# Two-mixer transformer block: convolution, local and stick-breaking attention, feed-forwards, gated embedding

A Trainium2 kernel in raw Bass, and a series of changes to it. Each change is traced through the code, then its result is given.

The kernel keeps the residual X in SBUF and streams 196 weight units through two slots; the sync engine loads each unit and a splitting pass makes a high and a low float32r part. The tensor engine multiplies these by split activations such as INH and INL into pairs of PSUM banks and raises unit_done for each unit. The vector engine evacuates most banks and raises bank_free, while the scalar engine computes squares, exponentials, first guesses of the norm scales and high parts. Shared work buffers such as TA, TB, SQ and the banks of PS are reused through every phase. Counting semaphores, waited on by absolute counts, are all that orders one engine after another.

## The inputs

The reference program's inputs, by name, type and shape:

~~~text
x: float32 [1, 1024, 1024]
norm1_g: float32 [1, 1024]
w_in: float32 [1, 1024, 2560]
q_norm_g: float32 [1, 64]
k_norm_g: float32 [1, 64]
rpb: float32 [1, 8, 15, 31]
dw_kernel: float32 [1, 31, 512]
dw_bias: float32 [1, 512]
conv_ln_g: float32 [1, 512]
conv_ln_b: float32 [1, 512]
w_out: float32 [1, 1024, 1024]
norm2_g: float32 [1, 1024]
w_gate: float32 [1, 1024, 2816]
w_up: float32 [1, 1024, 2816]
w_down: float32 [1, 2816, 1024]
p_2: float32 [1, 1, 1024, 256]
g_mix_pre_2: float32 [1, 1024]
w_in_2: float32 [1, 1024, 2048]
w_pool_2: float32 [1, 4, 128, 128]
pool_scale_2: float32 [1, 512]
g_sb_2: float32 [1, 512]
w_out_2: float32 [1, 1024, 1024]
g_mix_post_2: float32 [1, 1024]
g_mlp_pre_2: float32 [1, 1024]
w_up_2: float32 [1, 1024, 4096]
w_down_2: float32 [1, 4096, 1024]
g_mlp_post_2: float32 [1, 1024]
w_ple_gate_2: float32 [1, 1024, 1024]
w_ple_proj_2: float32 [1, 256, 1024]
g_ple_2: float32 [1, 1024]
~~~

## The kernel

This version passes the check below. Parts that the changes do not touch are left out, as marked.

~~~python
import concourse.bass as bass
from concourse import mybir
from contextlib import ExitStack
T = 1024
D = 1024
P = 128
KD = D // P
H2 = T // 2
EPS = 1e-6
GRID_W, ROWS, NA_ROWS, NA_COLS = 64, 16, 8, 16
HEADS, DH = 8, 64
TAPS = 31
PADT = TAPS // 2
FF1, FF2 = 2816, 4096
G = 4
NG1, TAIL = FF1 // P // G, FF1 // P % G
NG2 = FF2 // P // G
MASKED = -1.0e30
WINDOWS = (2, 4, 8, 16)
U_GLU = 0
U_QKV = U_GLU + 8
U_OUT = U_QKV + 12
U_FF = U_OUT + 8
U_TAIL = U_FF + NG1 * 3 * G
U_POOL = U_TAIL + 2 * TAIL + 4
U_QKV2 = U_POOL + 4
U_OUT2 = U_QKV2 + 12
U_MLP = U_OUT2 + 8
U_PLEP = U_MLP + NG2 * 2 * G
U_PLEG = U_PLEP + 4
U_END = U_PLEG + 8
class Chain:
    def __init__(self, eng, sem):
        self.eng, self.sem, self.base, self.local, self.i, self.per = eng, sem, 0, 0, None, 0
    def __call__(self, ins):
        ins.then_inc(self.sem, 1)
        self.local += 1
        return self.local
    def wait(self, mark=None):
        mark = self.local if mark is None else mark
        value = self.base + mark
        self.eng.wait_ge(self.sem, value if self.i is None else self.i * self.per + value)
    def enter(self, i, per):
        self.base, self.local, self.i, self.per = self.base + self.local, 0, i, per
    def leave(self, turns):
        assert self.local == self.per, (self.local, self.per)
        self.base, self.local, self.i = self.base + turns * self.per, 0, None
def key_rows(rp):
    first = [min(max(r - NA_ROWS // 2, 0), ROWS - NA_ROWS) for r in (2 * rp, 2 * rp + 1)]
    return first[0], first[1] + NA_ROWS - first[0]
def sb_tiles():
    out = []
    for h in range(2):
        for half in range(2):
            for b in range(4 * half + 3, -1, -1):
                lo = max(0, b * P - half * H2)
                out.append((h, half, b, lo, H2 - lo))
    return out
GAINS = (("norm1", 8), ("norm2", 8), ("g_mix_pre", 8), ("g_mix_post", 8), ("g_mlp_pre", 8),
         ("g_mlp_post", 8), ("g_ple", 8), ("q_g", 1), ("k_g", 1), ("dw_bias", 4), ("ln_g", 4),
         ("ln_b", 4), ("pool_scale", 4), ("g_sb", 4))
def up32(n):
    return -(-n // 32) * 32
def gains_at():
    at, out = 0, {}
    for name, n in GAINS:
        out[name] = at
        at += n
    return out
def program(nc, x, w_glu, w_qkv, w_out, w_ff, w_ffd, w_tail, w_taild, gains, taps, rpb,
            p_t, w_in2, w_pool, w_out2, w_mlp, w_mlpd, w_plep, w_pleg, out):
    f32, f32r = mybir.dt.float32, mybir.dt.float32r
    ALU, ACT = mybir.AluOpType, mybir.ActivationFunctionType
    ctx = ExitStack()
    with ctx:
        base = 16512
        def at(name, shape, offset, dt=f32):
            return nc.alloc_sbuf_tensor_at(name, shape, dt, offset=base + offset)
        def sem(name):
            return ctx.enter_context(nc.semaphore(name))
        KB32 = 4 * KD * T
        X = at("residual", [P, KD, T], 0)
        INH = at("input_hi", [P, KD, T], KB32, f32r)
        INL = at("input_lo", [P, KD, T], 2 * KB32, f32r)
# ... lines 85 to 87 left out
        RAW = at("weight_raw", [P, 2, 1024], W0)
        WH = at("weight_hi", [P, 2, 1024], W0 + 8192, f32r)
        WL = at("weight_lo", [P, 2, 1024], W0 + 16384, f32r)
        S0 = W0 + 24576
        RS = at("token_scale", [P, T], S0)
        SQ = at("squares", [P, T], S0 + 4096)
        TA = at("work_a", [P, T], S0 + 8192)
        TB = at("work_b", [P, T], S0 + 12288)
        TC = at("work_c", [P, T], S0 + 16384)
        C0 = S0 + 20480
        IDENT = at("identity", [P, P], C0)
        MEAN = at("mean_all", [P, P], C0 + 512)
        MEANH = at("mean_head", [P, P], C0 + 1024)
        NGAIN = gains.shape[1]
        GN = at("gains_sb", [P, NGAIN], C0 + 1536)
        TP = at("taps_sb", [P, 4, TAPS], C0 + 1536 + up32(4 * NGAIN))
        C1 = C0 + 1536 + up32(4 * NGAIN) + up32(16 * TAPS)
        EPSC = at("eps_col", [P, 2], C1)
        ZERO = at("zero_col", [P, 1], C1 + 64)
        GS = at("qk_gain", [P, 2], C1 + 32)
        UP = at("glu_padded", [P, 4, T + 2 * PADT], 0)
        UW = 4 * (T + 2 * PADT)
        U4 = up32(4 * UW)
        BT = [at(f"bias_table{i}", [P, 16, GRID_W], U4 + 4096 * i) for i in range(2)]
        BI = at("bias_inner", [P, 9, GRID_W], U4 + 8192)
        SB = [at(f"scores{i}", [P, 9 * GRID_W], U4 + 8192 + 2304 * (i + 1)) for i in range(2)]
        ST = at("softmax_stats", [P, 3, 16], U4 + 8192 + 3 * 2304)
        OC = [at(f"attn_out{c}", [P, T], up32(c * UW)) for c in range(4)]
        QH, QL, KH, KL = (at(n, [P, T], QK0 + 4096 * i, f32r)
                          for i, n in enumerate(("q_hi", "q_lo", "k_hi", "k_lo")))
        V = at("v_tokens", [P, 8, P], QK0 + 16384)
        PT = [at(f"probs_t{i}", [P, 5, P], QK0 + 20480 + 2560 * i) for i in range(2)]
        Y = at("conv_out", [P, 4, T], R2)
        NEG = at("masked_tile", [P, T], R2 + 16384)
        LT = [at(f"ln_work{c}", [P, T], R2 + 16384 + 4096 * c) for c in range(4)]
        HH = at("hidden_hi", [P, G, T], R2, f32r)
        HL = at("hidden_lo", [P, G, T], R2 + 16384, f32r)
        UB = at("pool_u", [P, 4, T], R2)
        OB = [at(f"sb_out{c}", [P, T], QK0 + 16384 + 4096 * c) for c in range(4)]
        V2 = at("v2_tokens", [P, 8, P], R2 + 16384)
        NTRI = at("minus_tri", [P, P], R2 + 20480)
        NONE = at("minus_ones", [P, P], R2 + 20992)
        NMASK = at("diag_masked", [P, P], R2 + 21504)
        KEEP = at("diag_keep", [P, P], R2 + 22016)
        WP = at("w_pool_sb", [P, 4, P], R2 + 22528)
        EX = [at(f"sb_e{i}", [P, H2], R2 + 24576 + 2048 * i) for i in range(2)]
        SP_ = [at(f"sb_softplus{i}", [P, H2], R2 + 28672 + 2048 * i) for i in range(2)]
        RUN = [at(f"sb_running{i}", [P, H2], o) for i, o in enumerate((S0 + 4096, R2 + 22528))]
        AW = [at("sb_weights0", [P, H2], S0 + 6144), TA[:, 0:H2]]
        MM = at("branch_out", [P, KD, T], QK0)
        PPH = at("ple_in_hi", [P, 2, T], 2 * KB32, f32r)
        PPL = at("ple_in_lo", [P, 2, T], 2 * KB32 + 8192, f32r)
        GL = at("gate_lo", [P, KD, T], QK0, f32r)
        EMB = at("embedding", [P, KD, T], KB32)
        GT = at("gate_out", [P, KD, T], R2)
        PPF = at("ple_in", [P, 2, T], 2 * KB32 + 16384)
        PS = ctx.enter_context(nc.psum_tensor("ps", [P, 8, H2], f32))
        def bank(b, n=2):
            return PS[:, b:b + n, :].rearrange("p b t -> p (b t)")
        names = """w_loaded0 w_loaded1 w_hi w_split unit_done bank_free consts_ready gains_in x_in0 x_in1 x_in2 x_in3
            split_hi split_lo sq_ready sq_added mean_done ln_exp scale_ready
# ... lines 149 to 162 left out
        def g(name, k=0):
            return GN[:, g_of[name] + k:g_of[name] + k + 1]
        BD = nc.dram_tensor("bias_tables", [HEADS, P, 16 * GRID_W], f32).ap()
        N_TABLE_DMAS = 2 * (HEADS + NA_COLS - 1)
        @block.sync
        def _(sp):
            def load_unit(u, slot, src, width=1024):
                if not isinstance(u, int) or u >= 2:
                    sp.wait_ge(s["w_split"], u - 1)
                sp.dma_start(RAW[:, slot, 0:width], src).then_inc(s[f"w_loaded{slot}"], 16)
            def load_units(u0, w, n, width=1024):
                with sp.Fori(0, n // 2) as i:
                    for slot in range(2):
                        load_unit(i * 2 + u0 + slot, slot, w[bass.ds(i * 2 + slot, 1), :, :]
                                  .rearrange("u p n -> (u p) n"), width)
# ... lines 178 to 197 left out
            for j in range(2):
                load_unit(U_OUT + j, j % 2, w_out[j])
            sp.wait_ge(s["mix_lo"], 8)
            for k in range(4):
                sp.dma_start(X[:, 2 * k:2 * k + 2, :], x[:, 2 * k:2 * k + 2, :]).then_inc(s[f"x_in{k}"], 16)
# ... lines 203 to 215 left out
            for j in range(16):
                load_unit(U_POOL + j, j % 2, w_in2[j])
                if j == 1:
                    sp.wait_ge(s["unit_done"], U_POOL)
                    sp.dma_start(WP[:], w_pool).then_inc(s["pool_w_in"], 16)
            load_units(U_OUT2, w_out2, 8)
# ... lines 222 to 265 left out
            def splits(u0, n, width=1024):
                with pool.Fori(0, n // 2) as i:
                    for slot in range(2):
                        split(i * 2 + (u0 + slot), slot, i * 16 + 8 * u0 + 16, width)
# ... lines 270 to 294 left out
            def add_square(k):
                pool.wait_ge(s["sq_ready"], 6 * KD + k + 1)
                pool.wait_ge(s["sq_added"], 6 * KD + k)
                pool_.tensor_tensor(SQ[:], (TA, TB)[k % 2][:], SQ[:] if k else ZERO[:].to_broadcast([P, T]),
                                    ALU.add).then_inc(s["sq_added"], 1)
# ... lines 300 to 308 left out
        def _(pe):
            mm = nc.tensor.matmul
            def unit(u, slot, b, kc=8, nc_=1, inh=INH, inl=INL, k_ready=None):
                pe.wait_ge(s["w_split"], u + 1)
                for k in range(kc):
                    if k_ready:
                        k_ready(k)
                    last = chunk(slot, b, k, kc, nc_, inh, inl)
                last.then_inc(s["unit_done"], 1)
            def chunk(slot, b, k, kc=8, nc_=1, inh=INH, inl=INL):
                n = P * nc_
# ... lines 320 to 327 left out
                return last
            def first_two(u, k_ready, inh=INH, inl=INL):
                order = [(j, k) for k in range(6) for j in range(2)] + [(0, 6), (0, 7), (1, 6), (1, 7)]
                for j, k in order:
                    if k == 0:
                        pe.wait_ge(s["w_split"], u + j + 1)
                    if j == 0:
                        k_ready(k)
                    last = chunk(j, 2 * j, k, inh=inh, inl=inl)
                    if k == KD - 1:
                        last.then_inc(s["unit_done"], 1)
            def mean(mat, src, b, signal):
                for h in range(2):
                    last = mm(PS[:, b + h, :], mat[:], src[:, h * H2:(h + 1) * H2], start=True, stop=True)
                last.then_inc(s[signal], 1)
            def inputs(hi0, lo0):
                def ready(k):
                    pe.wait_ge(s["split_hi"], hi0 + k + 1)
                    pe.wait_ge(s["split_lo"], lo0 + k + 1)
                return ready
            pe.wait_ge(s["consts_ready"], 1)
            first_two(0, inputs(0, 0))
            for u in range(2, 8):
                if u == 2:
                    pe.wait_ge(s["sq_added"], KD)
                    mean(MEAN, SQ, 6, "mean_done")
                if u == 3:
# ... lines 355 to 358 left out
            for c in range(4):
# ... lines 360 to 368 left out
                def head_sum(j):
                    def at_chunk(k):
                        if k == 3 - 2 * j:
                            pe.wait_ge(s["qk_sq"], 2 * c + j + 1)
                            if c == 3 and j:
                                pe.wait_ge(s["ln_cent"], 4)
                            if c and j:
                                pe.wait_ge(s["attn_out_done"], c)
                            elif c:
                                pe.wait_ge(s["pt_sb"], 16 * c)
                            mean(MEANH, (SQ, TC)[j], 4 + 2 * j, "norm_sum")
                    return at_chunk
                if c == 0:
                    pe.wait_ge(s["bank_free"], 6)
                unit(u + 1, (u + 1) % 2, 2 * ((u + 1) % 2), k_ready=head_sum(0))
                pe.wait_ge(s["bank_free"], u + 1)
                unit(u + 2, u % 2, 2 * (u % 2), k_ready=head_sum(1))
                def scores(n):
                    h, rp = n // 8, n % 8
                    ks, nk = key_rows(rp)
# ... lines 389 to 394 left out
                    for q, k_, step in ((QH, KH, 0), (QH, KL, 1), (QL, KH, 2)):
                        for b, w in ((0, 512), (1, nk * GRID_W - 512)):
                            if w:
                                last = mm(PS[:, 2 + b, 0:w], q[lo:lo + DH, rp * P:(rp + 1) * P],
                                          k_[lo:lo + DH, ks * GRID_W + b * 512:ks * GRID_W + b * 512 + w],
                                          start=(step == 0), stop=(step == 2))
                    last.then_inc(s["scores_done"], 1)
                def turn(n):
                    _, nk = key_rows(n % 8)
# ... lines 404 to 408 left out
                    for b in range(5 if nk == 9 else 4):
                        w = P if b < 4 else GRID_W
                        last = nc.tensor.transpose(PS[0:w, 4 + b // 4, (b % 4) * P:(b % 4 + 1) * P],
                                                   SB[n % 2][:, b * P:b * P + w], IDENT[:])
                    last.then_inc(s["pt_done"], 1)
                def values(n):
                    h, rp = n // 8, n % 8
# ... lines 416 to 418 left out
                    for b in range(nb):
                        w = P if b < 4 else GRID_W
                        last = mm(PS[DH * h:DH * (h + 1), 6 + rp // 4, (rp % 4) * P:(rp % 4 + 1) * P],
                                  V[0:w, ks // 2 + b, DH * h:DH * (h + 1)], PT[n % 2][0:w, b, :],
                                  start=(b == 0), stop=(b == nb - 1), skip_group_check=True)
                    last.then_inc(s["pv_done"], 1)
                pe.wait_ge(s["bank_free"], u + 3)
                scores(0)
                if c:
                    pe.wait_ge(s["attn_out_done"], c)
                for b in range(8):
                    last = nc.tensor.transpose(PS[:, 6 + b // 4, (b % 4) * P:(b % 4 + 1) * P],
                                               TC[:, b * P:(b + 1) * P], IDENT[:])
                last.then_inc(s["v_tr"], 1)
                if c == 3:
                    pe.wait_ge(s["ln_ssq"], 3)
# ... lines 435 to 442 left out
            for j in range(8):
# ... lines 444 to 452 left out
                else:
                    pe.wait_ge(s["aux_free"], 1)
                def mix_ready(k):
                    pe.wait_ge(s["mix_hi"], k + 1)
                    pe.wait_ge(s["mix_lo"], k + 1)
                unit(u, j % 2, 2 * (j % 4), k_ready=mix_ready if j == 0 else None)
            def scale_sum(squares):
                pe.wait_ge(s["sq_added"], squares)
                mean(MEAN, SQ, 6, "mean_done")
            def scale_left(n):
                pe.wait_ge(s["scale_ready"], n)
            def ff_group(i, u0, n_h, up, split0, first=False, ready=None, scale=0):
                for j in range(2 if first else 0, up * n_h):
                    u = i * (up * G + G) + (u0 + j)
                    if first and j == 2:
                        pe.wait_ge(s["bank_free"], u0 - 2)
                        first_two(u0, ready)
                        pe.wait_ge(s["bank_free"], u0)
                        scale_sum(scale * KD)
                    if j < 4:
                        if not first:
                            pe.wait_ge(s["bank_free"], u - j + (-1 if j < 2 else 0))
                    else:
                        pe.wait_ge(s["bank_free"], u - 3)
                    if first and j == 3:
                        scale_left(scale)
                    unit(u, j % 2, 2 * (j % 4))
                for m in range(4):
                    u = i * (up * G + G) + (u0 + up * n_h + m)
                    if up * n_h >= 4 and m < 2:
                        pe.wait_ge(s["bank_free"], u - m - (2 if m == 0 else 0))
                    else:
                        pe.wait_ge(s["bank_free"], u - 1)
                    def hidden(k):
                        pe.wait_ge(s["ff_hi"], i * n_h + (split0 + k + 1))
                        pe.wait_ge(s["ff_lo"], i * n_h + (split0 + k + 1))
                    unit(u, m % 2, 4 * (m % 2), kc=n_h, nc_=2, inh=HH, inl=HL,
                         k_ready=hidden if m == 0 else None)
# ... lines 491 to 493 left out
            ff_group(0, U_TAIL, TAIL, 2, NG1 * G)
            pe.wait_ge(s["bank_free"], U_POOL - 1)
            first_two(U_POOL, inputs(2 * KD, 2 * KD))
            pe.wait_ge(s["bank_free"], U_POOL)
            scale_sum(3 * KD)
            for j in range(2, 4):
                if j == 3:
                    scale_left(3)
                unit(U_POOL + j, j % 2, 2 * (j % 4))
            pe.wait_ge(s["pool_w_in"], 16)
            def pool_product(j):
                pe.wait_ge(s["pool_d"], j + 1)
                b = 4 + 2 * (j % 2)
                for h in range(2):
                    last = mm(PS[:, b + h, :], WP[:, j, :], UB[:, j, h * H2:(h + 1) * H2], start=True, stop=True)
                last.then_inc(s["pool_y"], 1)
            pe.wait_ge(s["sb_const"], 1)
            tile = 0
            for c in range(4):
                u = U_QKV2 + 3 * c
                pe.wait_ge(s["bank_free"], u - 1)
                if c:
                    pe.wait_ge(s["sb_exp"], tile)
                for j in range(3):
                    pe.wait_ge(s["bank_free"], u + j - 1)
                    unit(u + j, (u + j) % 2, 2 * ((u + j) % 2))
                    if c == 0 and j < 2:
                        pe.wait_ge(s["bank_free"], U_QKV2)
                        for m in (2 * j, 2 * j + 1):
                            if j:
                                pe.wait_ge(s["pool_done"], m - 1)
                            pool_product(m)
                pe.wait_ge(s["bank_free"], u + 3)
                if c == 0:
                    pe.wait_ge(s["pool_done"], 4)
                if c:
                    pe.wait_ge(s["sb_on"], c)
                for b in range(8):
                    last = nc.tensor.transpose(PS[:, 4 + b // 4, (b % 4) * P:(b % 4 + 1) * P],
                                               TC[:, b * P:(b + 1) * P], IDENT[:])
                last.then_inc(s["v2_tr"], 1)
                pe.wait_ge(s["q2_hi"], 2 * c + 2)
                pe.wait_ge(s["q2_lo"], 2 * c + 2)
                pe.wait_ge(s["bank_free"], u + 3)
                tiles = sb_tiles()
                def z_tile(n):
                    h, half, b, lo, w = tiles[n]
                    r = DH * h
                    if n >= 4:
                        pe.wait_ge(s["sb_exp"], c * len(tiles) + n - 3)
                    for q, k_, step in ((QH, KH, 0), (QL, KH, 1), (QH, KL, 2)):
                        last = mm(PS[:, n % 4, lo:], k_[r:r + DH, b * P:(b + 1) * P],
                                  q[r:r + DH, half * H2 + lo:(half + 1) * H2],
                                  start=(step == 0), stop=(step == 2), skip_group_check=True)
                    last.then_inc(s["sb_z"], 1)
                def cum_tile(n):
                    h, half, b, lo, w = tiles[n]
# ... lines 551 to 558 left out
                    mm(PS[:, n % 4, lo:], NTRI[:], SP_[n % 2][:, lo:], start=False, stop=True,
                       skip_group_check=True).then_inc(s["sb_cum"], 1)
                def pv_tile(n):
                    h, half, b, lo, w = tiles[n]
                    pe.wait_ge(s["sb_exp"], c * len(tiles) + n + 1)
                    if n == 0:
                        pe.wait_ge(s["v2_ready"], c + 1)
                        if c:
                            pe.wait_ge(s["sb_on"], c)
                    mm(PS[DH * h:DH * (h + 1), 6 + half, lo:], V2[:, b, DH * h:DH * (h + 1)],
                       AW[n % 2][:, lo:], start=(b == 4 * half + 3), stop=(b == 0),
                       skip_group_check=True).then_inc(s["sb_pv"], 1)
                z_tile(0)
                z_tile(1)
                for n in range(len(tiles)):
                    if n + 2 < len(tiles):
                        z_tile(n + 2)
                    cum_tile(n)
                    if n:
                        pv_tile(n - 1)
                pv_tile(len(tiles) - 1)
                tile += len(tiles)
                if c < 3:
                    pe.wait_ge(s["sb_osq"], c + 1)
                    mean(MEANH, TA, 4, "sb_osum")
            def mix_ready(k):
                if k == 2:
                    pe.wait_ge(s["sb_osq"], 4)
                    mean(MEANH, TA, 4, "sb_osum")
                pe.wait_ge(s["mix_hi"], 8 + k + 1)
                pe.wait_ge(s["mix_lo"], 8 + k + 1)
            pe.wait_ge(s["sb_exp"], tile)
            first_two(U_OUT2, mix_ready)
            for j in range(2, 8):
                u = U_OUT2 + j
                if j >= 4:
                    pe.wait_ge(s["bank_free"], u - 3)
                elif j == 2:
                    pe.wait_ge(s["sb_on"], 4)
                unit(u, j % 2, 2 * (j % 4))
            pe.wait_ge(s["bank_free"], U_MLP)
            scale_sum(4 * KD)
            ff_group(0, U_MLP, G, 1, NG1 * G + TAIL, first=True, ready=inputs(3 * KD, 3 * KD), scale=5)
            with pe.Fori(1, NG2) as i:
                ff_group(i, U_MLP, G, 1, NG1 * G + TAIL)
            for m in range(4):
# ... lines 605 to 612 left out
                def p_ready(k):
                    pe.wait_ge(s["ple_hi"], k + 1)
                    pe.wait_ge(s["ple_lo"], k + 1)
# ... lines 616 to 627 left out
        def _(act):
# ... lines 629 to 632 left out
            def square(src, dst):
                n = sq_count[0]
                if n >= 2:
                    act.wait_ge(s["sq_added"], n - 1)
                act_.activation(dst, src, ACT.Square).then_inc(s["sq_ready"], 1)
                sq_count[0] += 1
            def first_guess(ps, dst, wait, value, signal, scale=1.0):
                act.wait_ge(s[wait], value)
                act_.preload_act_table_set(lnexp)
                chain(act_.activation(dst, ps, ACT.Ln, bias=EPSC[:, 0:1], scale=scale))
                chain.wait()
                act_.activation(dst, dst, ACT.Exp, scale=-0.5).then_inc(s[signal], 1)
            def hi(k, src, gain):
                act_.activation(INH[:, k, :], src, ACT.Identity, scale=gain).then_inc(s["split_hi"], 1)
            act.wait_ge(s["gains_in"], 32)
            act.wait_ge(s["consts_ready"], 1)
# ... lines 649 to 681 left out
            MIX = [Y[:, c, :] for c in range(4)] + [OC[c][:] for c in range(4)]
            def mix_hi(k, src):
                copy(INH[:, k, :], src).then_inc(s["mix_hi"], 1)
            for c in range(4):
                def head_square(j):
                    act.wait_ge(s["bank_free"], U_QKV + 3 * c + j + 1)
                    if j and c:
                        act.wait_ge(s["v_tr"], c)
                    act_.activation((SQ, TC)[j][:], (TA, TB)[j][:], ACT.Square).then_inc(s["qk_sq"], 1)
                def head_hi(j):
                    act.wait_ge(s["qk_scaled"], 2 * c + j + 1)
                    if j == 0 and c:
                        act.wait_ge(s["scores_done"], 16 * c)
                    copy((QH, KH)[j][:], (TA, TB)[j][:]).then_inc(s["qk_hi"], 1)
# ... lines 696 to 709 left out
                for n in range(16):
                    _, nk = key_rows(n % 8)
                    w = nk * GRID_W
                    def exps(m):
                        wm = key_rows(m % 8)[1] * GRID_W
                        act.wait_ge(s["scores_max"], 16 * c + m + 1)
                        act_.activation(SB[m % 2][:, 0:wm], SB[m % 2][:, 0:wm], ACT.Exp, scale=-1.0,
                                        bias=ST[:, 0, m:m + 1], accum_out=ST[:, 1, m:m + 1])\
                            .then_inc(s["probs_done"], 1)
# ... lines 719 to 729 left out
                    if c == 3 and 8 <= n < 15:
                        if n == 8:
                            act.wait_ge(s["unit_done"], U_OUT)
                            act.wait_ge(s["ln_silu"], 4)
                        mix_hi(n - 8, MIX[n - 8])
# ... lines 735 to 746 left out
            for k in range(KD):
                if k < KD - 1:
                    act.wait_ge(s["bank_free"], U_OUT + k + 1)
                    square(X[:, k, :], (TA, TB)[k % 2][:])
            act.wait_ge(s["unit_done"], U_FF)
            for k in range(KD):
                if k == 2:
# ... lines 754 to 757 left out
            def ff_hi(i, u0, n_h, up, h0):
                for n in range(n_h):
                    act.wait_ge(s["bank_free"], i * (up * G + G) + (u0 + up * n + 1))
                    if up == 2:
                        act_.activation(TB[:], TA[:], ACT.Silu).then_inc(s["ff_silu"], 1)
                    else:
                        act_.activation(TB[:], TA[:], ACT.Square).then_inc(s["ff_silu"], 1)
                    if up == 2:
                        act.wait_ge(s["ff_h"], i * n_h + (h0 + n + 1))
                        src = TC
                    else:
                        act.wait_ge(s["ff_silu"], i * n_h + (h0 + n + 1))
                        src = TB
                    act.wait_ge(s["unit_done"], i * (up * G + G) + u0)
                    copy(HH[:, n, :], src[:]).then_inc(s["ff_hi"], 1)
            with act.Fori(0, NG1) as i:
                ff_hi(i, U_FF, G, 2, 0)
            ff_hi(0, U_TAIL, TAIL, 2, NG1 * G)
            def two_chunks(u0, name):
                for m in range(4):
                    act.wait_ge(s["bank_free"], u0 + m + 1)
                    for k in (2 * m, 2 * m + 1):
                        hi(k, X[:, k, :], g(name, k))
                    for k in (2 * m, 2 * m + 1):
                        square(X[:, k, :], (TA, TB)[k % 2][:])
            two_chunks(U_TAIL + 2 * TAIL, "g_mix_pre")
            first_guess(bank(6), RS[:], "mean_done", 3, "ln_exp")
            act_.preload_act_table_set(lnexp)
            MIX2 = [UB[:, c, :] for c in range(4)] + [OB[c][:] for c in range(4)]
            tiles = sb_tiles()
            for c in range(4):
                for j in range(2):
                    act.wait_ge(s["bank_free"], U_QKV2 + 3 * c + j + 1)
                    if c:
                        act.wait_ge(s["sb_z"], c * len(tiles))
                    copy((QH, KH)[j][:], (TA, TB)[j][:]).then_inc(s["q2_hi"], 1)
                act.wait_ge(s["v2_tr"], c + 1)
                if c:
                    act.wait_ge(s["sb_pv"], c * len(tiles))
                copy(V2[:, :, :].rearrange("p b d -> p (b d)"), bank(4)).then_inc(s["v2_ready"], 1)
                def lse(n):
# ... lines 799 to 806 left out
                    chain.wait()
                    act_.activation(e, e, ACT.Ln, bias=1.0).then_inc(s["sb_lse"], 1)
                lse(0)
                for n in range(len(tiles)):
                    h, half, b, lo, w = tiles[n]
                    if n + 1 < len(tiles):
                        lse(n + 1)
                    act.wait_ge(s["sb_cum"], c * len(tiles) + n + 1)
                    if n >= 2:
                        act.wait_ge(s["sb_pv"], c * len(tiles) + n - 1)
                    act_.activation(AW[n % 2][:, lo:], PS[:, n % 4, lo:], ACT.Exp).then_inc(s["sb_exp"], 1)
                    if c == 3 and n % 3 == 0 and n < 21:
                        if n == 0:
                            act.wait_ge(s["unit_done"], U_OUT2)
                            act.wait_ge(s["pool_done"], 4)
                            act.wait_ge(s["sb_on"], 3)
                        mix_hi(n // 3, MIX2[n // 3])
                act.wait_ge(s["sb_pv"], (c + 1) * len(tiles))
                chain(copy(OB[c][:], bank(6)))
                chain.wait()
                act_.activation(TA[:], OB[c][:], ACT.Square).then_inc(s["sb_osq"], 1)
                first_guess(bank(4), TB[:], "sb_osum", c + 1, "sb_o0")
            act.wait_ge(s["sb_on"], 4)
            mix_hi(7, OB[3][:])
            for k in range(KD):
                act.wait_ge(s["bank_free"], U_OUT2 + k + 1)
                square(MM[:, k, :], (TA, TB)[k % 2][:])
            first_guess(bank(6), RS[:], "mean_done", 4, "ln_exp")
# ... lines 835 to 848 left out
            def embedding(m):
                act.wait_ge(s["unit_done"], U_PLEP + m + 1)
                chain(copy(EMB[:, 2 * m, :], bank((0, 0, 4, 0)[m])))
                copy(EMB[:, 2 * m + 1, :], bank((2, 2, 6, 2)[m])).then_inc(s["bank_free"], 1)
            embedding(0)
            first_guess(bank(6), RS[:], "mean_done", 6, "ln_exp")
# ... lines 855 to 860 left out
                if k == 0:
                    act.wait_ge(s["bank_free"], U_PLEG)
                    chain.wait()
                square(EMB[:, k, :], (TA, TB)[k % 2][:])
            def gate(k):
                act.wait_ge(s["unit_done"], U_PLEG + k + 1)
                act_.activation(GT[:, k, :], bank(2 * (k % 3)), ACT.Sigmoid).then_inc(s["bank_free"], 1)
            gate(0)
            gate(1)
            first_guess(bank(6), RS[:], "mean_done", 7, "ln_exp")
            for k in range(2, KD):
                gate(k)
        @block.vector
        def _(dve):
            chain = Chain(dve, s["dve_chain"])
            stt, tt, ts = dve_.scalar_tensor_tensor, dve_.tensor_tensor, dve_.tensor_scalar
            added = [0]
            def add_square():
                n = added[0]
                dve.wait_ge(s["sq_ready"], n + 1)
                if n % KD:
                    dve.wait_ge(s["sq_added"], n)
                t = (TA, TB)[n % 2]
                if n % KD == 0:
                    dve_.tensor_copy(SQ[:], t[:]).then_inc(s["sq_added"], 1)
                else:
                    tt(SQ[:], SQ[:], t[:], ALU.add).then_inc(s["sq_added"], 1)
                added[0] += 1
            def refine(ps, y0, scale=1.0):
                chain(stt(ps, ps, EPS / scale, y0, ALU.add, ALU.mult))
                chain.wait()
                chain(stt(ps, ps, -0.5 * scale, y0, ALU.mult, ALU.mult))
                chain.wait()
                return stt(y0, ps, 1.5, y0, ALU.add, ALU.mult)
            def lo(k, src, gain=1.0):
                stt(INL[:, k, :], src, gain, INH[:, k, :].bitcast(f32), ALU.mult, ALU.subtract)\
                    .then_inc(s["split_lo"], 1)
            def scale_from(n):
                dve.wait_ge(s["ln_exp"], n)
                refine(bank(6), RS[:]).then_inc(s["scale_ready"], 1)
                dve.wait_ge(s["scale_ready"], n)
# ... lines 902 to 927 left out
            for c in range(4):
                dve.wait_ge(s["unit_done"], 2 * c + 1)
                if c:
                    dve.wait_ge(s["glu_sig"], c)
                tt(TA[:], bank(4 * (c % 2)), RS[:], ALU.mult).then_inc(s["bank_free"], 1)
                dve.wait_ge(s["bank_free"], 2 * c + 1)
                if c:
                    conv(4 if c == 3 else 6)
                dve.wait_ge(s["unit_done"], 2 * c + 2)
                tt(TC[:], bank(4 * (c % 2) + 2), RS[:], ALU.mult).then_inc(s["bank_free"], 1)
                dve.wait_ge(s["bank_free"], 2 * c + 2)
# ... lines 939 to 942 left out
            MIX = [Y[:, c, :] for c in range(4)] + [OC[c][:] for c in range(4)]
            def mix_lo(k, src, n0):
                dve.wait_ge(s["mix_hi"], n0 + k + 1)
                tt(INL[:, k, :], src, INH[:, k, :].bitcast(f32), ALU.subtract).then_inc(s["mix_lo"], 1)
# ... lines 947 to 950 left out
                def evac(j, t):
                    dve.wait_ge(s["unit_done"], u + j + 1)
                    tt(t[:], bank(2 * ((u + j) % 2)), RS[:], ALU.mult).then_inc(s["bank_free"], 1)
                    dve.wait_ge(s["bank_free"], u + j + 1)
                def head_refine(j):
                    dve.wait_ge(s["qk_y0"], 2 * c + j + 1)
                    chain(refine(bank(4 + 2 * j), (SQ, TC)[j][:]))
                def head_scale(j):
                    t = (TA, TB)[j]
                    chain.wait()
                    stt(t[:], t[:], GS[:, j:j + 1], (SQ, TC)[j][:], ALU.mult, ALU.mult).then_inc(s["qk_scaled"], 1)
                def head_lo(j):
                    dve.wait_ge(s["qk_hi"], 2 * c + j + 1)
                    tt((QL, KL)[j][:], (TA, TB)[j][:], (QH, KH)[j][:].bitcast(f32), ALU.subtract)\
                        .then_inc(s["qk_lo"], 1)
# ... lines 966 to 1047 left out
            scale_from(2)
            def ff_lo(i, u0, n_h, up, h0, target, ff_first=False, after=None, beside=None):
                per = up * G + G
                for n in range(n_h):
                    b = 4 * (n % 2) if up == 2 else 2 * (n % 4)
                    dve.wait_ge(s["unit_done"], i * per + (u0 + up * n + 1))
                    if not (ff_first and n == 0):
                        dve.wait_ge(s["ff_silu"], i * n_h + (h0 + n))
                        dve.wait_ge(s["ff_lo"], i * n_h + (h0 + n))
                    if up == 2:
                        tt(TA[:], bank(b), RS[:], ALU.mult).then_inc(s["bank_free"], 1)
                        dve.wait_ge(s["bank_free"], i * per + (u0 + up * n + 1))
                        dve.wait_ge(s["unit_done"], i * per + (u0 + up * n + 2))
                        tt(TC[:], bank(b + 2), RS[:], ALU.mult).then_inc(s["bank_free"], 1)
                        dve.wait_ge(s["bank_free"], i * per + (u0 + up * n + 2))
                        dve.wait_ge(s["ff_silu"], i * n_h + (h0 + n + 1))
                        tt(TC[:], TC[:], TB[:], ALU.mult).then_inc(s["ff_h"], 1)
                        dve.wait_ge(s["ff_h"], i * n_h + (h0 + n + 1))
                        src = TC
                    else:
                        stt(TA[:], bank(b), 0.0, RS[:], ALU.max, ALU.mult).then_inc(s["bank_free"], 1)
                        dve.wait_ge(s["bank_free"], i * per + (u0 + up * n + 1))
                        dve.wait_ge(s["ff_silu"], i * n_h + (h0 + n + 1))
# ... lines 1071 to 1073 left out
                for m in range(4):
                    dve.wait_ge(s["unit_done"], i * per + (u0 + up * n_h + m + 1))
                    for c in range(2):
                        dst = target[:, 2 * m + c, :]
# ... lines 1078 to 1088 left out
            def tail_lo(m):
                if m:
                    add_square()
                for k in (2 * m, 2 * m + 1):
                    dve.wait_ge(s["split_hi"], 2 * KD + k + 1)
                    lo(k, X[:, k, :], g("g_mix_pre", k))
                add_square()
# ... lines 1096 to 1104 left out
            scale_from(3)
            def pool_in(j):
                dve.wait_ge(s["unit_done"], U_POOL + j + 1)
                tt(UB[:, j, :], bank(2 * (j % 4)), RS[:], ALU.mult).then_inc(s["bank_free"], 1)
                dve.wait_ge(s["bank_free"], U_POOL + j + 1)
            def pooled(j):
                w = WINDOWS[j]
                src, bufs, step = UB[:, j, :], [TA[:], TB[:]], 1
                while step < w:
                    dst = bufs[0]
                    chain(dve_.tensor_copy(dst[:, 0:step], src[:, 0:step]))
                    chain(tt(dst[:, step:], src[:, step:], src[:, 0:T - step], ALU.add))
                    chain.wait()
                    src, bufs, step = dst, bufs[::-1], 2 * step
                for t in range(w - 1):
                    chain(ts(src[:, t:t + 1], src[:, t:t + 1], float(w) / (t + 1), None, ALU.mult))
                chain.wait()
                stt(UB[:, j, :], src, 1.0 / w, UB[:, j, :], ALU.mult, ALU.subtract).then_inc(s["pool_d"], 1)
                dve.wait_ge(s["pool_d"], j + 1)
            def pool_out(j):
                dve.wait_ge(s["pool_y"], j + 1)
                ts(UB[:, j, :], bank(4 + 2 * (j % 2)), g("pool_scale", j), None, ALU.mult).then_inc(s["pool_done"], 1)
            pool_in(0)
            pool_in(1)
            pooled(0)
            pooled(1)
            pool_in(2)
            pooled(2)
            pool_in(3)
            pooled(3)
            MIX2 = [UB[:, c, :] for c in range(4)] + [OB[c][:] for c in range(4)]
            tiles = sb_tiles()
            for c in range(4):
                u = U_QKV2 + 3 * c
                def evac2(j, t):
                    dve.wait_ge(s["unit_done"], u + j + 1)
                    stt(t[:], bank(2 * ((u + j) % 2)), DH ** -0.5 if j == 0 else 1.0, RS[:],
                        ALU.mult, ALU.mult).then_inc(s["bank_free"], 1)
                    dve.wait_ge(s["bank_free"], u + j + 1)
                for j in range(2):
                    evac2(j, (TA, TB)[j])
                    dve.wait_ge(s["q2_hi"], 2 * c + j + 1)
                    tt((QL, KL)[j][:], (TA, TB)[j][:], (QH, KH)[j][:].bitcast(f32), ALU.subtract)\
                        .then_inc(s["q2_lo"], 1)
                    if c == 0:
                        pool_out(2 * j)
                        pool_out(2 * j + 1)
                evac2(2, TC)
                dve.wait_ge(s["q2_lo"], 2 * c + 2)
                for n in range(len(tiles)):
                    h, half, b, l0, w = tiles[n]
                    N = c * len(tiles) + n
                    sp_ = SP_[n % 2]
# ... lines 1158 to 1172 left out
                    if b * P >= half * H2:
                        chain(softplus)
                        chain.wait()
                        softplus = tt(sp_[:, l0:l0 + P], sp_[:, l0:l0 + P], KEEP[:], ALU.mult)
                    softplus.then_inc(s["sb_sp"], 1)
                    dve.wait_ge(s["sb_sp"], N + 1)
                    if c == 3 and n % 3 == 2 and n < 21:
                        mix_lo(n // 3, MIX2[n // 3], 8)
                dve.wait_ge(s["sb_o0"], c + 1)
                chain(refine(bank(4), TB[:]))
                chain.wait()
                stt(OB[c][:], OB[c][:], g("g_sb", c), TB[:], ALU.mult, ALU.mult).then_inc(s["sb_on"], 1)
                dve.wait_ge(s["sb_on"], c + 1)
            mix_lo(7, OB[3][:], 8)
            dve.wait_ge(s["mix_lo"], 16)
            for k in range(KD):
                dve.wait_ge(s["unit_done"], U_OUT2 + k + 1)
                dve_.tensor_copy(MM[:, k, :], bank(2 * (k % 4))).then_inc(s["bank_free"], 1)
                if k:
                    add_square()
# ... lines 1193 to 1232 left out
            for k in range(KD):
                chain(stt(MM[:, k, :], MM[:, k, :], g("g_mlp_post", k), RS[:], ALU.mult, ALU.mult))
                chain.wait()
                tt(X[:, k, :], X[:, k, :], MM[:, k, :], ALU.add).then_inc(s["post_x"], 1)
                dve.wait_ge(s["post_x"], KD + k + 1)
                if k:
                    dve.wait_ge(s["split_hi"], 4 * KD + k)
                    tt(GL[:, k - 1, :], X[:, k - 1, :], INL[:, k - 1, :].bitcast(f32), ALU.subtract)\
                        .then_inc(s["split_lo"], 1)
            dve.wait_ge(s["split_hi"], 5 * KD)
            tt(GL[:, KD - 1, :], X[:, KD - 1, :], INL[:, KD - 1, :].bitcast(f32), ALU.subtract)\
                .then_inc(s["split_lo"], 1)
            scale_from(7)
            for k in range(KD):
                chain(stt(EMB[:, k, :], EMB[:, k, :], g("g_ple", k), RS[:], ALU.mult, ALU.mult))
            chain.wait()
            for k in range(KD):
                dve.wait_ge(s["bank_free"], U_PLEG + k + 1)
                chain(tt(GT[:, k, :], GT[:, k, :], EMB[:, k, :], ALU.mult))
                chain.wait()
                tt(X[:, k, :], X[:, k, :], GT[:, k, :], ALU.add).then_inc(s["ple_out"], 1)
def units(w, k_chunks, cols):
    k, n = w.shape
    w = w.reshape(k // (P * k_chunks), k_chunks, P, n // cols, cols)
    return w.transpose(0, 3, 2, 1, 4).reshape(-1, P, k_chunks * cols)
def columns(*vectors):
    import numpy as np
    return np.concatenate([v.reshape(-1, P).T for v in vectors], axis=1)
def kernel(x, norm1_g, w_in, q_norm_g, k_norm_g, rpb, dw_kernel, dw_bias, conv_ln_g, conv_ln_b, w_out,
# ... lines 1262 to 1267 left out
    def interleave(*ws):
        return np.stack(ws, axis=1).reshape(-1, *ws[0].shape[1:])
    def chunks(a):
        return a.T.reshape(-1, P, T).transpose(1, 0, 2)
# ... lines 1272 to 1301 left out
    for name, a in arrays.items():
        arrays[name] = a = np.ascontiguousarray(a)
        aps[name] = nc.dram_tensor(name, a.shape, mybir.dt.from_np(a.dtype), kind="ExternalInput").ap()
    aps["out"] = nc.dram_tensor("out", (P, KD, T), mybir.dt.float32, kind="ExternalOutput").ap()
# ... lines 1306 to 1310 left out
~~~

## The check

Each version is built for the chip and then run in the instruction-level simulator with its race detector on. The run must end, and the outputs must be finite and agree with the reference within bounds. A version can fail by a data race (a PSUM bank conflict among them), a semaphore race, a deadlock, NaN or inf, wrong values, a read of memory that it has not written, or a refusal by the build. The simulator fills memory that was never written with NaN and refuses most reads of bytes that still belong to an earlier tile.

## Change 1, to the kernel above

~~~diff
--- before.py
+++ after.py
@@ -1183,7 +1183,8 @@
                 chain.wait()
                 stt(OB[c][:], OB[c][:], g("g_sb", c), TB[:], ALU.mult, ALU.mult).then_inc(s["sb_on"], 1)
                 dve.wait_ge(s["sb_on"], c + 1)
-            mix_lo(7, OB[3][:], 8)
+            for k in range(KD):
+                mix_lo(k, UB[:, k, :] if k < 4 else OB[k - 4][:], 8)
             dve.wait_ge(s["mix_lo"], 16)
             for k in range(KD):
                 dve.wait_ge(s["unit_done"], U_OUT2 + k + 1)
@@ -1242,15 +1243,18 @@
             dve.wait_ge(s["split_hi"], 5 * KD)
             tt(GL[:, KD - 1, :], X[:, KD - 1, :], INL[:, KD - 1, :].bitcast(f32), ALU.subtract)\
                 .then_inc(s["split_lo"], 1)
+            for k in range(KD):
+                add_square()
             scale_from(7)
             for k in range(KD):
                 chain(stt(EMB[:, k, :], EMB[:, k, :], g("g_ple", k), RS[:], ALU.mult, ALU.mult))
             chain.wait()
             for k in range(KD):
                 dve.wait_ge(s["bank_free"], U_PLEG + k + 1)
-                chain(tt(GT[:, k, :], GT[:, k, :], EMB[:, k, :], ALU.mult))
+                t = (TA, TB)[k % 2]
+                chain(tt(t[:], t[:], EMB[:, k, :], ALU.mult))
                 chain.wait()
-                tt(X[:, k, :], X[:, k, :], GT[:, k, :], ALU.add).then_inc(s["ple_out"], 1)
+                tt(X[:, k, :], X[:, k, :], t[:], ALU.add).then_inc(s["ple_out"], 1)
 def units(w, k_chunks, cols):
     k, n = w.shape
     w = w.reshape(k // (P * k_chunks), k_chunks, P, n // cols, cols)
~~~

The vector engine now makes all eight calls of mix_lo after the loop over c, adds eight calls of add_square before scale_from(7), and multiplies and adds from TA and TB instead of GT. Two things are to be checked: whether the waits on mix_lo, sb_osum, sb_o0 and sb_on around the last chunk form no cycle, and whether TA and TB hold the output of gate(k) when read.

The line `mix_lo(n // 3, MIX2[n // 3], 8)` is still in the loop. For c = 3 it writes INL chunks 0 to 6 at n = 2, 5, ..., 20 and lifts mix_lo from 8 to 15. mix_ready(0) to mix_ready(6) wait for 9 to 15. mix_ready(2) issues the mean for sb_osum 4; sb_o0 4, sb_on 4 and the new loop follow it. No wait points back, so there is no cycle.

The new loop writes chunks 0 to 6 again, and chunk 7. In `first_two` the reads of chunks 0 and 1 precede that mean, and the Trainium skill's TensorE page states that matmuls complete in program order. The reads of chunk 2 for j = 0 and j = 1 come behind the mean. The second mix_lo(2) waits only for mix_hi 11, reached long before. Nothing orders its write to `INL[:, 2, :]` after those reads, which is a data race.

At the second place gate(k) still writes GT, while TA and TB hold squares of EMB chunks 6 and 7. That fault lies at U_PLEG = 188; the race comes first, at U_OUT2 = 112.

Verdict: it fails with a data race.

Result: the version failed with a data race.

~~~text
RaceCondition: Single-core race (core 0)
WRITE(input_lo_51) without proper synchronization with prior op READ(input_lo_51) which is PE instruction #6907, but this WRITE is only synchronized with PE instructions through #6898.
Prior Instruction I-6893 :  PE Matmult out=[dt.float32@ps_set+1024:[[4096, 128], [1, 512]]] in=[dt.float32r@input_lo_51_set+2048:[[8192, 128], [1, 512]], dt.float32r@weight_hi_53_set+1280:[[2048, 128], [1, 128]]] start_tensor_calc=False stop_tensor_calc=False tile_size=(128, 128) tile_position=(0, 0) 
Current Instruction I-12848 : DVE TensorTensor wait:S[mix_hi]>=11 out=[dt.float32r@input_lo_51_set+2048:[[8192, 128], [1, 1024]]] in=[dt.float32@pool_u_94_set+2048:[[4096, 128], [1, 1024]], dt.float32@input_hi_50_set+2048:[[8192, 128], [1, 1024]]] op=AluOpType.subtract  update:S[mix_lo]++1
~~~

## Change 2, to the kernel above

~~~diff
--- before.py
+++ after.py
@@ -379,7 +379,7 @@
                             mean(MEANH, (SQ, TC)[j], 4 + 2 * j, "norm_sum")
                     return at_chunk
                 if c == 0:
-                    pe.wait_ge(s["bank_free"], 6)
+                    pe.wait_ge(s["bank_free"], 8)
                 unit(u + 1, (u + 1) % 2, 2 * ((u + 1) % 2), k_ready=head_sum(0))
                 pe.wait_ge(s["bank_free"], u + 1)
                 unit(u + 2, u % 2, 2 * (u % 2), k_ready=head_sum(1))
@@ -501,12 +501,15 @@
                     scale_left(3)
                 unit(U_POOL + j, j % 2, 2 * (j % 4))
             pe.wait_ge(s["pool_w_in"], 16)
-            def pool_product(j):
+            for j in range(4):
                 pe.wait_ge(s["pool_d"], j + 1)
-                b = 4 + 2 * (j % 2)
+                pe.wait_ge(s["bank_free"], U_POOL + 4)
+                if j >= 1:
+                    pe.wait_ge(s["pool_done"], j)
                 for h in range(2):
-                    last = mm(PS[:, b + h, :], WP[:, j, :], UB[:, j, h * H2:(h + 1) * H2], start=True, stop=True)
+                    last = mm(PS[:, 6 + h, :], WP[:, j, :], UB[:, j, h * H2:(h + 1) * H2], start=True, stop=True)
                 last.then_inc(s["pool_y"], 1)
+            pe.wait_ge(s["pool_done"], 4)
             pe.wait_ge(s["sb_const"], 1)
             tile = 0
             for c in range(4):
@@ -517,15 +520,7 @@
                 for j in range(3):
                     pe.wait_ge(s["bank_free"], u + j - 1)
                     unit(u + j, (u + j) % 2, 2 * ((u + j) % 2))
-                    if c == 0 and j < 2:
-                        pe.wait_ge(s["bank_free"], U_QKV2)
-                        for m in (2 * j, 2 * j + 1):
-                            if j:
-                                pe.wait_ge(s["pool_done"], m - 1)
-                            pool_product(m)
                 pe.wait_ge(s["bank_free"], u + 3)
-                if c == 0:
-                    pe.wait_ge(s["pool_done"], 4)
                 if c:
                     pe.wait_ge(s["sb_on"], c)
                 for b in range(8):
~~~

The tensor engine now runs all four pool products through banks 6 and 7 before the QKV2 units, and its bank_free wait under `if c == 0:` in the attention loop rises from 6 to 8. Two things are to be checked: whether pool_out can raise pool_done without a unit_done that comes only after those products, and whether pool_out reads the banks that each product writes.

`pool_out(2 * j)` stands in the vector engine's loop over c, behind `evac2(j, (TA, TB)[j])`. For c = 0 and j = 0, evac2 waits for unit_done `u + j + 1` = 101, because U_QKV2 is 100. Unit 100 raises that count. The tensor engine now issues unit 100 behind the whole product loop and behind `pe.wait_ge(s["pool_done"], 4)`.

Product 0 can run: pool_d 1 and bank_free `U_POOL + 4` = 100 come from the pooled and pool_in calls ahead of the loop over c. At j = 1 the tensor engine waits for pool_done 1. The count is 0 until pool_out(0); pool_out(0) is behind unit_done 101; unit 100 is behind pool_done. unit_done stays at 100 and the circle is closed.

The products all write `PS[:, 6 + h, :]`, banks 6 and 7, while pool_out reads `bank(4 + 2 * (j % 2))`, which is banks 4 and 5 for j = 0 and 2. Those hold the output of unit U_POOL + 2. This second fault would give wrong values, but pool_out(0) never starts.

Verdict: it deadlocks.

Result: the version deadlocked.

~~~text
DeadlockException: Deadlock detected!
simulate(): machine quiescent with 25 timeline(s) still parked — deadlock:
  core 0 I-12021: parked on SemWait { wait: SyncWait { sync_type: semaphore, id: 104, ant_name: Some("unit_done"), wait_mode: sem_ge_imm, wait_value: Some(101), wait_reg: None }, receive_overhead_ns: 7 }
  core 0 I-12023: parked on DeviceAcquire { device: Engine { engine: DVE, component: WAIT_STAGE }, role: OTHER, parts: DeviceParts { mask: 65535, mode: 0 } }
  core 0 I-382: parked on SemWait { wait: SyncWait { sync_type: semaphore, id: 103, ant_name: Some("w_split"), wait_mode: sem_ge_imm, wait_value: Some(103), wait_reg: None }, receive_overhead_ns: 0 }
  core 0 I-5268: parked on DeviceAcquire { device: Engine { engine: PE, component: WAIT_STAGE }, role: OTHER, parts: DeviceParts { mask: 65535, mode: 0 } }
[cut]
~~~

## Change 3, to the kernel above

~~~diff
--- before.py
+++ after.py
@@ -139,7 +139,6 @@
         PPL = at("ple_in_lo", [P, 2, T], 2 * KB32 + 8192, f32r)
         GL = at("gate_lo", [P, KD, T], QK0, f32r)
         EMB = at("embedding", [P, KD, T], KB32)
-        GT = at("gate_out", [P, KD, T], R2)
         PPF = at("ple_in", [P, 2, T], 2 * KB32 + 16384)
         PS = ctx.enter_context(nc.psum_tensor("ps", [P, 8, H2], f32))
         def bank(b, n=2):
@@ -578,24 +577,20 @@
                         pv_tile(n - 1)
                 pv_tile(len(tiles) - 1)
                 tile += len(tiles)
-                if c < 3:
-                    pe.wait_ge(s["sb_osq"], c + 1)
-                    mean(MEANH, TA, 4, "sb_osum")
-            def mix_ready(k):
-                if k == 2:
-                    pe.wait_ge(s["sb_osq"], 4)
-                    mean(MEANH, TA, 4, "sb_osum")
-                pe.wait_ge(s["mix_hi"], 8 + k + 1)
-                pe.wait_ge(s["mix_lo"], 8 + k + 1)
-            pe.wait_ge(s["sb_exp"], tile)
-            first_two(U_OUT2, mix_ready)
-            for j in range(2, 8):
+                pe.wait_ge(s["sb_osq"], c + 1)
+                mean(MEANH, TA, 4, "sb_osum")
+            for j in range(8):
                 u = U_OUT2 + j
                 if j >= 4:
                     pe.wait_ge(s["bank_free"], u - 3)
+                elif j == 0:
+                    pe.wait_ge(s["sb_exp"], tile)
                 elif j == 2:
                     pe.wait_ge(s["sb_on"], 4)
-                unit(u, j % 2, 2 * (j % 4))
+                def mix_ready(k):
+                    pe.wait_ge(s["mix_hi"], 8 + k + 1)
+                    pe.wait_ge(s["mix_lo"], 8 + k + 1)
+                unit(u, j % 2, 2 * (j % 4), k_ready=mix_ready if j == 0 else None)
             pe.wait_ge(s["bank_free"], U_MLP)
             scale_sum(4 * KD)
             ff_group(0, U_MLP, G, 1, NG1 * G + TAIL, first=True, ready=inputs(3 * KD, 3 * KD), scale=5)
@@ -783,7 +778,6 @@
             two_chunks(U_TAIL + 2 * TAIL, "g_mix_pre")
             first_guess(bank(6), RS[:], "mean_done", 3, "ln_exp")
             act_.preload_act_table_set(lnexp)
-            MIX2 = [UB[:, c, :] for c in range(4)] + [OB[c][:] for c in range(4)]
             tiles = sb_tiles()
             for c in range(4):
                 for j in range(2):
@@ -815,12 +809,6 @@
                     if n >= 2:
                         act.wait_ge(s["sb_pv"], c * len(tiles) + n - 1)
                     act_.activation(AW[n % 2][:, lo:], PS[:, n % 4, lo:], ACT.Exp).then_inc(s["sb_exp"], 1)
-                    if c == 3 and n % 3 == 0 and n < 21:
-                        if n == 0:
-                            act.wait_ge(s["unit_done"], U_OUT2)
-                            act.wait_ge(s["pool_done"], 4)
-                            act.wait_ge(s["sb_on"], 3)
-                        mix_hi(n // 3, MIX2[n // 3])
                 act.wait_ge(s["sb_pv"], (c + 1) * len(tiles))
                 chain(copy(OB[c][:], bank(6)))
                 chain.wait()
@@ -864,7 +852,11 @@
                 square(EMB[:, k, :], (TA, TB)[k % 2][:])
             def gate(k):
                 act.wait_ge(s["unit_done"], U_PLEG + k + 1)
-                act_.activation(GT[:, k, :], bank(2 * (k % 3)), ACT.Sigmoid).then_inc(s["bank_free"], 1)
+                if k < 2:
+                    act.wait_ge(s["sq_added"], 7 * KD)
+                else:
+                    act.wait_ge(s["ple_out"], k - 1)
+                act_.activation((TA, TB)[k % 2][:], bank(2 * (k % 3)), ACT.Sigmoid).then_inc(s["bank_free"], 1)
             gate(0)
             gate(1)
             first_guess(bank(6), RS[:], "mean_done", 7, "ln_exp")
@@ -1248,9 +1240,10 @@
             chain.wait()
             for k in range(KD):
                 dve.wait_ge(s["bank_free"], U_PLEG + k + 1)
-                chain(tt(GT[:, k, :], GT[:, k, :], EMB[:, k, :], ALU.mult))
+                t = (TA, TB)[k % 2]
+                chain(tt(t[:], t[:], EMB[:, k, :], ALU.mult))
                 chain.wait()
-                tt(X[:, k, :], X[:, k, :], GT[:, k, :], ALU.add).then_inc(s["ple_out"], 1)
+                tt(X[:, k, :], X[:, k, :], t[:], ALU.add).then_inc(s["ple_out"], 1)
 def units(w, k_chunks, cols):
     k, n = w.shape
     w = w.reshape(k // (P * k_chunks), k_chunks, P, n // cols, cols)
~~~

The interleaved mix_hi calls go from the scalar engine, the tensor engine issues the U_OUT2 units one by one after the last sb_osum mean, and TA and TB replace GT. Two things are to be checked: whether mix_hi reaches every count that mix_lo waits for, and whether each gate(k) write to TA or TB follows the last read of its earlier contents.

The vector engine keeps `mix_lo(n // 3, MIX2[n // 3], 8)` in its tile loop. For c = 3 and n = 2 this is mix_lo(0), which waits for mix_hi 8 + 0 + 1 = 9. The first mixer accounts for 8. On the scalar engine the seven calls that made 9 to 15 are deleted, and `mix_hi(7, OB[3][:])` is what remains, behind `act.wait_ge(s["sb_on"], 4)`.

sb_on rises once per c, in the `stt` after the 24 tiles, so it stands at 3. The fourth increment lies behind tiles 3 to 23 on the vector engine, and those lie behind mix_lo(0). mix_hi 9 needs sb_on 4, and sb_on 4 needs mix_hi 9: a deadlock. sb_sp stops at 72 + 3 = 75, so tile 3 has no softplus for the other two engines to work on. Even past this, mix_hi would end at 9, with mix_lo(1) asking for 10.

The gate writes are ordered: gate(0) and gate(1) wait for sq_added 56, after the last square is added, and gate(k) waits for ple_out `k - 1`, after chunk k - 2 is read. The kernel stops long before them.

Verdict: it deadlocks.

Result: the version deadlocked.

~~~text
DeadlockException: Deadlock detected!
simulate(): machine quiescent with 42 timeline(s) still parked — deadlock:
  core 0 I-10192: parked on SemWait { wait: SyncWait { sync_type: semaphore, id: 169, ant_name: Some("sb_cum"), wait_mode: sem_ge_imm, wait_value: Some(76), wait_reg: None }, receive_overhead_ns: 4 }
  core 0 I-12662: parked on SemWait { wait: SyncWait { sync_type: semaphore, id: 153, ant_name: Some("mix_hi"), wait_mode: sem_ge_imm, wait_value: Some(9), wait_reg: None }, receive_overhead_ns: 7 }
  core 0 I-12664: parked on DeviceAcquire { device: Engine { engine: DVE, component: WAIT_STAGE }, role: OTHER, parts: DeviceParts { mask: 65535, mode: 0 } }
[cut]
~~~
